# A change to a kernel

A Trainium2 kernel in raw Bass. Each change is traced through the code before it is run; then its result is given, and at the end why.

## The inputs

From the reference program:

~~~python
D_MODEL = 1024
BATCH = 1
SEQ = 256
DEPTH = 2
DEC_BATCH = 8
DEC_SEQ = 8
PAST_LEN = 2048
PAGE_SIZE = 128
MIX_W = D_MODEL
GROUP_W = MIX_W // 4
HEAD_DIM = 64
N_HEADS = GROUP_W // HEAD_DIM
RWKV_DECAY_RANK = 32
RWKV_ICL_RANK = 32
RWKV_GATE_RANK = 64
RWKV_GN_EPS = 64e-5
RWKV_COLS = 3 * GROUP_W + RWKV_DECAY_RANK + RWKV_ICL_RANK + RWKV_GATE_RANK
CONV_K = 4
RG_BLOCKS = N_HEADS
RG_BLOCK_W = GROUP_W // RG_BLOCKS
RG_C = 8.0
RG_COLS = 2 * GROUP_W
GDN_COLS = 4 * GROUP_W + 2 * N_HEADS
GLA_DK = HEAD_DIM // 2
GLA_GATE_RANK = 16
GLA_TAU = 16.0
GLA_COLS = 2 * N_HEADS * GLA_DK + 2 * GROUP_W + GLA_GATE_RANK
IN_COLS = RWKV_COLS + RG_COLS + GDN_COLS + GLA_COLS
D_FF = ((8 * D_MODEL // 3 + 127) // 128) * 128
CHUNK = 64
NORM_EPS = 1e-6
IN_SPLITS = [RWKV_COLS, RWKV_COLS + RG_COLS, RWKV_COLS + RG_COLS + GDN_COLS]
GDN_SPLITS = [3 * GROUP_W, 4 * GROUP_W, 4 * GROUP_W + N_HEADS]
kernel_name = 'hybrid_rwkv7_rglru_gdn_gla_macaron_step'
F32 = jnp.float32
~~~

The reference program's inputs, by name, type and shape:

~~~text
x_prompt: float32 [1, 256, 1024]
x_sample: float32 [8, 8, 1024]
state_rwkv_shift: float32 [2, 8, 896]
state_rwkv_wkv: float32 [2, 8, 4, 64, 64]
state_rglru_conv: float32 [2, 8, 3, 256]
state_rglru_h: float32 [2, 8, 256]
state_gdn_conv: float32 [2, 8, 3, 768]
state_gdn_S: float32 [2, 8, 4, 64, 64]
state_gla_S: float32 [2, 8, 4, 32, 64]
norm_ffn1: float32 [2, 1024]
ffn1_gate: float32 [2, 1024, 2816]
ffn1_up: float32 [2, 1024, 2816]
ffn1_down: float32 [2, 2816, 1024]
norm_mix: float32 [2, 1024]
w_in: float32 [2, 1024, 3224]
w_out: float32 [2, 1024, 1024]
rwkv_mu: float32 [2, 896]
rwkv_w0: float32 [2, 256]
rwkv_w2: float32 [2, 32, 256]
rwkv_a0: float32 [2, 256]
rwkv_a2: float32 [2, 32, 256]
rwkv_g2: float32 [2, 64, 256]
rwkv_k_k: float32 [2, 256]
rwkv_k_a: float32 [2, 256]
rwkv_r_k: float32 [2, 4, 64]
rwkv_ln_w: float32 [2, 256]
rwkv_ln_b: float32 [2, 256]
rg_conv_w: float32 [2, 4, 256]
rg_conv_b: float32 [2, 256]
rg_wa: float32 [2, 4, 64, 64]
rg_ba: float32 [2, 256]
rg_wx: float32 [2, 4, 64, 64]
rg_bx: float32 [2, 256]
rg_lambda: float32 [2, 256]
gdn_conv_w: float32 [2, 4, 768]
gdn_A_log: float32 [2, 4]
gdn_dt_bias: float32 [2, 4]
gdn_norm_w: float32 [2, 64]
gla_g2: float32 [2, 16, 128]
gla_gb: float32 [2, 128]
gla_norm_w: float32 [2, 64]
norm_ffn2: float32 [2, 1024]
ffn2_gate: float32 [2, 1024, 2816]
ffn2_up: float32 [2, 1024, 2816]
ffn2_down: float32 [2, 2816, 1024]
norm_final: float32 [1024]
~~~

## The kernel

This version passes the check below. Parts that the changes do not touch are left out, as marked.

~~~python
from contextlib import ExitStack
import numpy as np
import concourse.bass as bass
from concourse import mybir
F32, F32R, U32 = mybir.dt.float32, mybir.dt.float32r, mybir.dt.uint32
ACT = mybir.ActivationFunctionType
ALU = mybir.AluOpType
D, DEPTH, SEQ, DECB, DECT = 1024, 2, 256, 8, 8
TOK = SEQ + DECB * DECT
GW, HD, NH, DK = 256, 64, 4, 32
CH = 64
NC = TOK // CH
# ... lines 13 to 20 left out
RING = 4
FFN_UNITS = 3 * FT
IN_TILES = 26
# ... lines 24 to 32 left out
T_RW, T_SMALL, T_GDN, T_GLA, T_RG, T_Z, T_GT, T_RGG = 0, 3, 8, 14, 18, 20, 22, 24
# ... lines 34 to 57 left out
    at, out = 0, {}
# ... lines 59 to 67 left out
CST, CSTN = columns([
    ("hones", 128), ("ones", 128), ("tri", 256),
    ("lev", 7 * 64), ("cmask", TOK), ("seqm", 8), ("seqh", 4), ("e6", 1), ("e12", 1), ("gne", 1),
    ("one", 1), ("nf", 8)])
SIN, SINN = columns([("shift", 7 * 8), ("rgc", 2 * 8 * 3), ("h", 2 * 8), ("gc", 6 * 8 * 3)])
SOUT, SOUTN = columns([("shift", 7 * 9), ("rgc", 2 * 9 * 3), ("h", 2 * 9), ("gc", 6 * 9 * 3)])
MST, MSTN = columns([("rw", 2 * NSEQ * 64), ("gdn", 2 * NSEQ * 64), ("gla", NSEQ * 64)])
RWP = 1 + SEQ + DECB * (1 + DECT)
CVP = 3 + SEQ + DECB * (3 + DECT)
MIX_SIGNALS = {
    "padded": ("pads", "rg_pads"), "xm": 7, "lora_in": 1, "lora_mm": 3, "sg": 2, "ra": 2,
# ... lines 79 to 81 left out
    "rw_rows_mm": 3, "rw_rows": 3, "conv": 6, "gdn_act": ("beta", "sp_dt", "cqk", "gsq", "cq", "gdn_rn"),
# ... lines 83 to 85 left out
    "lks": 6, "gla_lev": 7, "gla_take": 14, "lBl": 1, "leB": 1, "lkd": 1, "v_rows_mm": 1, "v_rows": 1, "gla_rows_mm": 1, "gla_rows": 1, "rg_hb": 1,
    "xc": 2, "rg_mm": 2, "rg_gates": 4, "sp_lam": 1, "rg_y": 2, "rg_a": 1, "rg_b2": 1, "rg_b": 1, "rg_h": 2,
    "rg_kept": 1, "rgc_kept": 1, "lS_mm": 1, "lS": 4, "o_ready": 4, "o_hi": 4, "o_lo": 4, "eye0": 1, "eye1": 1, "inv_mm0": 10, "inv_mm1": 10, "XY0": 11, "XY1": 11, "T0": 5, "T1": 5,
    "ltm_read": 1, "across0": 4, "across1": 4,
    "R0_mm": 2, "R0T": 2, "rR_mm": 4, "gR_mm": 4, "rR": 4,
    "gR": 4, "rU_mm": 4, "gU_mm": 4, "rU": 4, "gU": 4, "rM_mm": 4, "gM_mm": 4, "rM": 8, "gM": 8, "gla_out": 1, "out_mm": 1, "silus": 1, "gated1": 1, "gated2": 1,
# ... lines 92 to 98 stand in the diff
        self.sem, self.n, self.given, self.name = ctx.enter_context(nc.semaphore(name)), n, 0, name
    def upto(self, layer, k=None):
        return layer * self.n + (self.n if k is None else k)
# ... lines 102 to 106 left out
        self.sem, self.whole, self.at = whole.sem, whole, at
# ... lines 108 to 114 left out
        self.eng, self.own, self.layer, self.last, self.wait = eng, own, layer, None, wait
    def __call__(self, ins, sig=None):
# ... lines 117 to 122 left out
def program(nc, xT, wts, par, cst, sin, mst, yT, sout, mout):
    with ExitStack() as ctx:
# ... lines 125 to 152 left out
        ps = ctx.enter_context(nc.psum_tensor("ps", [128, 8, 512], F32))
# ... lines 154 to 158 left out
        def C(name, i=0, n=None):
            at, w = CST[name]
            return cs[:, at + i:at + i + (w if n is None else n)]
        PT = "q (p t) -> q p t"
        CP = "q (c p t) -> q c p t"
# ... lines 164 to 167 left out
        rVt, kLt, bLt = (A(u, 640, CP, c=NC, p=2) for u in (18, 20, 22))
# ... lines 169 to 173 left out
        gla = A(43, 1280, "q (k t) -> q k t", k=4)
# ... lines 175 to 177 left out
        xm = A(60, 7 * TOK, PT, p=7)
        sg, cum, Pinv = (A(u, 640, PT, p=2) for u in (67, 69, 71))
        Pprev, kmod, bPi, kPi, kk = (A(u, 640, PT, p=2) for u in (26, 28, 30, 32, 38))
        ra, rsq, rtm = (A(u, 640, PT, p=2) for u in (47, 49, 40))
# ... lines 182 to 190 left out
        lVt = A(75, 640, CP, c=NC, p=2)
        lkt = A(77, 320, "q (c p t) -> q c p t", c=NC, p=2)
        lkd, ltm, lmin = (A(u, 320) for u in (79, 24, 25))
        lE = [A(73, 320), A(66, 320)]
        lB = lnt[:]
# ... lines 196 to 221 left out
        chain_l = chain[:, 1024:1280].rearrange("q (c v) -> q c v", c=4)
# ... lines 223 to 229 left out
        half = [slice(0, 64), slice(64, 128)]
        I64 = [lev[half[b], 0, :] for b in range(2)]
        def seqs(v, pad, first=0, n=DECT):
            at = (pad + SEQ) if pad else SEQ
            flat = v[..., at:at + DECB * (DECT + pad)]
            if len(v.shape) == 2:
                return flat.rearrange("q (s t) -> q s t", s=DECB)[:, :, first:first + n]
            return flat.rearrange("q p (s t) -> q p s t", s=DECB)[:, :, :, first:first + n]
        def chunked(v):
            return v.rearrange("q p (c t) -> q c p t", c=NC)
        def splits(layer, first, count, split, eng):
            with eng.Fori(0, count // RING) as i:
                for k in range(RING):
                    split(layer, first + k, i)
            for k in range(count // RING * RING, count):
                split(layer, first + k)
# ... lines 246 to 251 left out
        def banks(bank, runs, w=64):
            lo, hi = runs
            flat = ps[:, bank:bank + 3, :].rearrange("q b t -> q (b t)") if bank <= 5 else \
                ps[:, bank:8, :].rearrange("q b t -> q (b t)")
# ... lines 256 to 268 stand in the diff
        def chunks_of(level):
            return NC if level <= 2 else DEC
        def pairs_of(v, level):
            return v.rearrange("q (p c) s -> q p (c s)", p=2)[:, :, 0:chunks_of(level) * CH]
        def products_of(level):
            if level == 5:
                return ps[:, 2, :].rearrange("q (p t) -> q p t", p=2)
            return ps[:, 2:4, 0:chunks_of(level) * CH]
# ... lines 277 to 283 left out
        v_step, a_step, g_step = signal("v_step", V_STEPS), signal("a_step", A_STEPS), signal("g_step", G_STEPS)
# ... lines 285 to 291 left out
        S = {}
# ... lines 293 to 304 left out
        def on(eng, layer, s, k=None):
# ... lines 306 to 357 left out
        def _(pe):
# ... lines 359 to 380 left out
            def norm_sums(layer, which):
                on(pe, layer, "sq_sum", which + 1)
                pe.matmul(ps[:, 7, 0:TOK], C("ones"), nsq[:, 0, :], start=True, stop=True).then_inc(sum_mm.sem, 1)
# ... lines 384 to 421 left out
            def ffn(layer, f):
# ... lines 423 to 475 left out
            def each(fn, chunks=range(NC)):
# ... lines 477 to 481 left out
            def cht(v, c, p, b):
                return v[half[b], p, c * CH:(c + 1) * CH]
            def lora(layer):
                on(pe, layer, "lora_in")
                lo = P("lora", 0, 256)
                for rows, bank in ((slice(0, 32), 4), (slice(32, 64), 6), (slice(64, 128), 2)):
                    if bank == 2:
                        on(pe, layer, in_read, RING)
                    for p in range(2):
                        ins = pe.matmul(ps[:, bank + p, 0:TOK], lo[rows, p * 128:p * 128 + 128], xm[rows, 6, :], start=True, stop=True)
                    put(ins, "lora_mm")
            def ones64(b):
                return C("hones")[half[b], 64 * b:64 * b + 64]
            def rw_sums(layer):
                on(pe, layer, "sg")
                on(pe, layer, "kk_sq")
                for p in range(2):
                    for b in range(2):
                        ins = pe.matmul(ps[half[b ^ p], 4 + p, 0:TOK], ones64(b), rsq[half[b], p, :], start=True, stop=True)
                put(ins, "kk_sum")
            def rk_sums(layer):
# ... lines 503 to 509 stand in the diff
                    return pe.matmul(ps[half[b], three_banks[c // 2], ((c % 2) * 2 + p) * 128:][:, 0:128],
                                     cht(src, c, p, b), rhs[half[b], c, p].rearrange("q k t -> q (k t)"),
                                     start=True, stop=True)
                put(each(f), name)
            def rw_products(layer):
# ... lines 515 to 517 left out
                on(pe, layer, "bPi")
                on(pe, layer, "kPi")
                on(pe, layer, "rw_gc")
                on(pe, layer, "kk_rn")
                products(bPi, kkr, (2, 3, 6), "rw_pairs")
                products(kPi, kkr, (4, 5, 7), "rw_pairs")
            def to_rows(src, bank, name):
                def f(c, p, b):
                    return pe.matmul(ps[half[b ^ p], bank + p, c * CH:c * CH + CH], cht(src, c, p, b), I64[b], start=True, stop=True)
                put(each(f), name)
            def rw_rows(layer):
                on(pe, layer, "rw_pairs_read")
                to_rows(xm[:, 4:6], 2, "rw_rows_mm")
                to_rows(kPi, 4, "rw_rows_mm")
                to_rows(bPi, 6, "rw_rows_mm")
            def gdn_sums(layer):
                on(pe, layer, "gsq")
                on(pe, layer, "Gc")
                for k in range(4):
                    for b in range(2):
                        ins = pe.matmul(ps[half[b ^ k % 2], 4 + k, 0:TOK], ones64(b), gsq[half[b], k, :], start=True, stop=True)
                put(ins, "gdn_sum")
            def gdn_decay(layer):
                on(pe, layer, "gcum")
                on(pe, layer, "rw_rows")
# ... lines 543 to 552 left out
            def gdn_base(layer):
# ... lines 554 to 556 left out
                for c in range(NC):
                    for b in range(2):
                        ins = pe.matmul(ps[half[b], 4, 2 * c:2 * c + 2], small[R, c * CH:(c + 1) * CH], sel[R, :, 64 * b], start=True, stop=True)
# ... lines 560 to 574 left out
            def gla_level(layer, l):
# ... lines 576 to 581 left out
                kk_, qq_ = (gla[:, 1, :], gla[:, 0, :]) if l == 0 else (lks[l % 2], lqs[l % 2])
                for c in range(NC if l <= 3 else DEC):
                    for h in range(NH):
                        r = slice(DK * h, DK * h + DK)
                        t = slice(c * CH, (c + 1) * CH)
                        ins = pe.matmul(ps[half[h % 2], 4 + h // 2, t], kk_[r, t], qq_[r, t], start=True, stop=True)
                put(ins, "gla_lev")
            def gla_rows(layer):
                on(pe, layer, "lkd")
                on(pe, layer, "rg_gates")
                for c in range(NC):
                    for h in range(NH):
                        r = slice(DK * h, DK * h + DK)
                        ins = pe.matmul(ps[half[h % 2], 6 + h // 2, c * DK:c * DK + DK],
                                        lkd[r, c * CH:(c + 1) * CH], lev[r, 0, DK * (h % 2):DK * (h % 2) + DK], start=True, stop=True)
                put(ins, "gla_rows_mm")
            def gla_values(layer):
                on(pe, layer, "gdn_rows")
                to_rows(gla[:, 2:4], 6, "v_rows_mm")
            def rg_gate(layer, g):
                if g == 0:
                    on(pe, layer, "R0T")
                    on(pe, layer, "xc")
                else:
                    on(pe, layer, "rg_gates", 2)
# ... lines 607 to 610 left out
            def inverse_unit(p, c, at):
                return ps[at, 2 + p, c * CH:c * CH + CH]
            def last_unit(p, c, rows, at):
                return ps[rows, 2, p * 256 + c * CH + at:p * 256 + c * CH + at + 32]
            def inverse_t(layer, g, l):
                on(pe, layer, f"XY{g}", 2 * l)
                if l == 1:
                    on(pe, layer, "rw_rows" if g == 0 else "XY0")
                for c in range(chunks_of(l)):
                    for p in range(2):
                        m = NC * p + c
                        for b in range(2):
                            if l == 5:
                                first, second = quarter[2 * b], quarter[2 * b + 1]
                                ins = pe.matmul(last_unit(p, c, second, 0), low[g][first, p, c, 32:64], X[g][first, m, 0:32],
# ... lines 626 to 629 left out
            def inverse_y(layer, g, l):
# ... lines 631 to 633 left out
                for c in range(chunks_of(l)):
                    for p in range(2):
                        m = NC * p + c
                        for b in range(2):
                            if l == 5:
                                first, second = quarter[2 * b], quarter[2 * b + 1]
                                ins = pe.matmul(last_unit(p, c, first, 32), Tm[g][second, m, 0:32], Y[g][second, m, 32:64],
# ... lines 641 to 646 left out
            def decode_products(layer, g):
                if g == 0:
                    on(pe, layer, "v_rows")
# ... lines 650 to 658 left out
                            ins = pe.matmul(out[half[b ^ p], p, :, t], (Mrw, Mgdn)[g][half[b], p, 1 + q, :], rhs, start=True, stop=True)
                put(ins, "R0_mm")
            def recurrences(layer):
# ... lines 662 to 670 stand in the diff
                    return ps[half[b], R_BANK[g], (c == DEC) * 128 + p * 64:(c == DEC) * 128 + p * 64 + 64]
                def r_products(c):
                    for g in range(2):
# ... lines 674 to 677 left out
                        for cc in ((0, DEC) if c == 0 else (c,)):
                            for p in range(2):
                                for b in range(2):
                                    o = at_r(g, cc, p, b)
                                    if cc == DEC:
                                        ins = pe.matmul(o, dec_out[g][half[b], 0, p, :], I64[b], start=True, stop=(g == 1))
                                    elif cc:
                                        a_ = kkr[half[b], cc, p, 0, :] if g == 0 else cht(kbe, cc, p, b)
                                        ins = pe.matmul(o, a_, chain_of[g][half[b], cc, p, :], start=True, stop=(g == 1))
                                    if g == 0:
                                        ins = pe.matmul(o, CD[half[b], cc, p, 0, :], rVt[half[b], cc, p, :], start=(cc == 0), stop=True)
# ... lines 689 to 691 left out
                    for p in range(2):
                        for b in range(2):
                            o = ps[half[b], M_BANK[0], p * 64:p * 64 + 64]
                            pe.matmul(o, kLt[half[b], c, p, :], rVt[half[b], c, p, :], start=(p == 0), stop=False, skip_group_check=True)
                            if c:
                                pe.matmul(o, I64[b], chain_of[0][half[b], c, p, :], start=False, stop=False, skip_group_check=True)
                def u_products(c):
# ... lines 699 to 701 left out
                    for g in range(2):
                        on(pe, layer, ("rR", "gR")[g], c + 1)
                        for cc in ((0, DEC) if c == 0 else (c,)):
                            for p in range(2):
                                for b in range(2):
                                    rhs = bvt[half[b], 0, p, :] if g and cc == 0 else RR[g][half[b], cc, p, :]
                                    ins = pe.matmul(at_r(g, cc, p, b), Y[g][half[b], NC * p + cc], rhs, start=True, stop=True)
                        put(ins, ("rU_mm", "gU_mm")[g])
                def m_products(c):
                    for g in ((1, 0) if c == DEC - 1 else (0, 1)):
                        on(pe, layer, ("rU", "gU")[g], c + 1)
                        for p in range(2):
                            for b in range(2):
                                o = ps[half[b], M_BANK[g], p * 64:p * 64 + 64]
                                if g == 0:
                                    ins = pe.matmul(o, bLt[half[b], c, p, :], UU[0][half[b], c, p, :], start=False, stop=True,
                                                    skip_group_check=True)
                                else:
                                    ins = pe.matmul(o, gkdt[half[b], c, p, :], UU[1][half[b], c, p, :], start=True, stop=True)
# ... lines 721 to 738 stand in the diff
                def gla_within():
                    on(pe, layer, in_read)
                    for c in range(NC):
                        for p in range(2):
                            for b in range(2):
                                into(2, c, p, b, lVt[half[b], c, p, :], At[half[b], p, c, :])
                def gla_states():
# ... lines 746 to 752 stand in the diff
                    on(pe, layer, "lS")
                    for c in range(1, DEC):
                        for p in range(2):
                            for b in range(2):
                                r = slice(DK * (2 * p + b), DK * (2 * p + b) + DK)
                                ins = into(2, c, p, b, chain_l[r, c, :], lqe[r, c * CH:(c + 1) * CH])
# ... lines 759 to 832 left out
            def out_part(layer, n):
# ... lines 834 to 836 left out
                ks = ((2, 3), (4, 5), (0, 1), (6, 7))[n]
# ... lines 838 to 967 left out
        def _(act):
            def split_hi(layer, n, i=0):
# ... lines 970 to 972 left out
                act.activation(wh[:, s, :], raw_of(layer, n), ACT.Copy).then_inc(hi_ready.sem, 1)
            def first_split():
                split_hi(0, 0)
                act.wait_ge(norms_in.sem, 16)
                for k in range(KT):
                    act.wait_ge(x_in[k // 2].sem, 16)
                    act.activation(xh[:, k, :], x[:, k, :], ACT.Copy, scale=P("n1", k)).then_inc(xh_ready.sem, 1)
# ... lines 980 to 985 left out
            def norm_split(layer, which, name):
                if which < 2:
                    act.preload_act_table_set("natural_log_exp_and_others")
                for k in range(KT):
# ... lines 990 to 992 left out
                    act.activation(xh[:, k, :], x[:, k, :], ACT.Copy, scale=P(name, k)).then_inc(xh_ready.sem, 1)
# ... lines 994 to 1001 left out
            def ffn(layer, f):
                base = f * FFN2
                def gate(m, i):
                    t = layer * 2 * FT + f * FT + i * 2 + m
                    act.wait_ge(gs_ready.sem, t + 1)
                    act.activation(gus[:, m, :], gus[:, m, :], ACT.Silu).then_inc(sil_ready.sem, 1)
                    split_hi(layer, base + RING + 2 * m + 1, i)
                    act.wait_ge(act_ready.sem, t + 1)
                    at = bass.ds(i * 2 + m, 1)
                    act.activation(hid_h[:, at, :].rearrange("q a t -> q (a t)"), gus[:, m, :], ACT.Copy).then_inc(hh_ready.sem, 1)
                    split_hi(layer, base + RING + 2 * m + 2, i)
                with act.Fori(0, FT // 2) as i:
                    for m in range(2):
                        gate(m, i)
                splits(layer, base + 2 * FT + RING + 1, min(FT - 1, (DEPTH - layer) * UNITS - RING - base - 2 * FT) - 1, split_hi, act)
            for layer in range(DEPTH):
                st = Steps(act, a_step, layer, plain)
                def say(ins, name):
                    return st(ins, S[name])
                def fetch(dst, src, sem, of=layer):
                    act.dma_start(dst, src[bass.ds(of, 1), :, :].rearrange("a q n -> (a q) n")).then_inc(sem.sem, 16)
# ... lines 1023 to 1025 left out
                def inverse_t(g, l):
                    on(act, layer, f"inv_mm{g}", 2 * l - 1)
                    dst, src = pairs_of(Tm[g], l), products_of(l)
                    if l > 1:
                        dst, src = halves(dst, 1 << l, 0), halves(src, 1 << l, 0)
                    say(act.activation(dst, src, ACT.Copy), f"T{g}")
                def across(g, l):
# ... lines 1033 to 1036 left out
                    st(act.activation(Yx[g][half[1], 0:n], Y[g][half[0], NC:NC + n], ACT.Copy))
                    say(act.activation(Yx[g][half[0], 0:n], Y[g][half[1], NC:NC + n], ACT.Copy), f"across{g}")
# ... lines 1039 to 1041 left out
                def eye(g):
                    if g == 0:
                        act.wait_ge(lo_ready.sem, layer * UNITS + IN0 + LATE)
                    say(act.activation(Y[g], lev[:, 0, :].unsqueeze(1).broadcast_to([128, 10, CH]), ACT.Copy), f"eye{g}")
                def pieces(p):
                    return ((half[0], half[1]), (half[1], half[0])) if p else ((slice(0, 128), slice(0, 128)),)
                def home(dst, bank, name=None):
                    for p in range(2):
                        for to, at in pieces(p):
# ... lines 1051 to 1056 stand in the diff
                            st(act.activation(dst[to, k, :], ps[at, 4 + k, 0:TOK], ACT.Ln, bias=C("e12")[to]))
                    st.settle()
                def decode_out(g):
                    on(act, layer, "R0_mm", g + 1)
                    home(dec_out[g], 6, "R0T")
# ... lines 1062 to 1076 left out
                def r_evac(name, dst, c):
                    n = 2 if c == 0 else 1
                    on(act, layer, name + "_mm", c + 1)
                    say(act.activation(both(dst, c), ps[:, R_BANK[0], 0:n * 128].rearrange("q (c p t) -> q c p t", c=n, p=2), ACT.Copy), name)
                def m_evac(c):
                    on(act, layer, "rM_mm", c + 1)
                    t_ = c * CH + CH - 1
# ... lines 1084 to 1120 left out
                act.wait_ge(S["xm"].sem, S["xm"].upto(layer, 1))
# ... lines 1122 to 1156 left out
                for p in range(2):
                    say(act.activation(rw_g[:, p, :], ps[:, 2 + p, 0:TOK], ACT.Copy), "rw_gc")
# ... lines 1159 to 1161 left out
                say(act.activation(lnt[R, :], lnt[R, :], ACT.Ln, bias=C("one")[R]), "sp_dt")
                say(act.activation(tiny[:, 11:13], tiny[:, 11:13], ACT.Ln, bias=C("one")), "sp_lam")
                say(act.activation(ltm, ltm, ACT.Ln, bias=C("one")), "gla_ln")
                ahead(8)
                ahead(9)
# ... lines 1167 to 1173 stand in the diff
                home(bLt, 6, "rw_rows")
                act.wait_ge(S["Gb_mm"].sem, S["Gb_mm"].upto(layer))
                for p in range(2):
                    say(act.activation(Gb[:, p, :], ps[:, 6 + p, 0:TOK], ACT.Copy), "Gb")
# ... lines 1178 to 1211 left out
                say(act.activation(kq[:, :, :, 1, :], chunked(cq[:, 0:2, :]), ACT.Copy), "kq_q")
# ... lines 1213 to 1218 left out
                on(act, layer, "gdn_rows_mm", 2)
                home(gkdt, 6, "gdn_rows")
                on(act, layer, "gdn_rows_mm", 1)
# ... lines 1222 to 1228 stand in the diff
                ahead(21)
                ahead(22)
                decode_out(0)
# ... lines 1232 to 1246 left out
                say(act.activation(lB, lB, ACT.Exp, scale=1.0 / GLA_TAU), "leB")
# ... lines 1248 to 1250 left out
                say(act.activation(lkt[:].rearrange("q c p t -> q p c t"),
                                   ps[:, 6:8, 0:NC * DK].rearrange("q p (c t) -> q p c t", c=NC), ACT.Copy), "gla_rows")
# ... lines 1253 to 1313 left out
            for n, k in enumerate((KT - 1, *range(KT - 1))):
                act.wait_ge(x_new.sem, DEPTH * 24 - KT + n + 1)
                act.activation(nsq[:, k, :], x[:, k, :], ACT.Square).then_inc(sq_ready.sem, 1)
                if k in (0, 1):
                    act.wait_ge(sq_ready.sem, DEPTH * 24 + n + 1)
                    act.activation(x[:, k, :], x[:, k, :], ACT.Copy, scale=C("nf", k, 1)).then_inc(a_step.sem, 1)
            act.wait_ge(sum_mm.sem, DEPTH * 3 + 1)
            act.activation(lnt[:], ps[:, 7, 0:TOK], ACT.Ln, bias=C("e6"), scale=1.0 / D).then_inc(a_step.sem, 1)
            act.wait_ge(a_step.sem, DEPTH * A_STEPS + 3)
# ... lines 1323 to 1326 left out
        def _(ve):
            tt, ts, stt = ve.tensor_tensor, ve.tensor_scalar, ve.scalar_tensor_tensor
# ... lines 1329 to 1332 left out
            def add(k, scale):
                stt(x[:, k, :], ps[:, k, 0:TOK], scale, x[:, k, :], ALU.mult, ALU.add).then_inc(x_new.sem, 1)
# ... lines 1335 to 1340 left out
            def norm_low(layer, which, name, adds=None):
# ... lines 1342 to 1346 left out
                for k in range(KT):
                    ve.wait_ge(xh_ready.sem, layer * 24 + which * KT + k + 1)
                    stt(xl[:, k, :], x[:, k, :], P(name, k), xh[:, k, :].bitcast(F32), ALU.mult, ALU.subtract).then_inc(xl_ready.sem, 1)
# ... lines 1350 to 1356 left out
            def ffn(layer, f):
                base = f * FFN2
                split_lo(layer, base + RING)
                apart(ve, rstd_ready, rstd_ready.upto(layer, 2 * f + 1))
                def gate(m, i):
                    t = layer * 2 * FT + f * FT + i * 2 + m
                    ve.wait_ge(unit_used.sem, layer * UNITS + i * RING + base + 2 * m + 2)
                    tt(gus[:, m, :], ps[:, 2 * m, 0:TOK], rstd[:], ALU.mult).then_inc(gs_ready.sem, 1)
                    tt(gus[:, 2 + m, :], ps[:, 2 * m + 1, 0:TOK], rstd[:], ALU.mult).then_inc(gu_read.sem, 1)
                    ve.wait_ge(sil_ready.sem, t + 1)
                    ve.wait_ge(gu_read.sem, t + 1)
                    tt(gus[:, m, :], gus[:, m, :], gus[:, 2 + m, :], ALU.mult).then_inc(act_ready.sem, 1)
                    split_lo(layer, base + RING + 2 * m + 1, i)
                    ve.wait_ge(hh_ready.sem, t + 1)
                    at = bass.ds(i * 2 + m, 1)
                    tt(hid_l[:, at, :].rearrange("q a t -> q (a t)"), gus[:, m, :],
                       hid_h[:, at, :].rearrange("q a t -> q (a t)").bitcast(F32), ALU.subtract).then_inc(hl_ready.sem, 1)
                    split_lo(layer, base + RING + 2 * m + 2, i)
                with ve.Fori(0, FT // 2) as i:
                    for m in range(2):
                        gate(m, i)
                splits(layer, base + 2 * FT + RING + 1, min(FT - 2, (DEPTH - layer) * UNITS - RING - base - 2 * FT) - 1, split_lo, ve)
            for layer in range(DEPTH):
                st = Steps(ve, v_step, layer, plain)
                def say(ins, name):
                    return st(ins, S[name])
                def evac(m):
                    ve.wait_ge(unit_used.sem, layer * UNITS + IN0 + m + 1)
                    src = ps[:, m if m < RING else m % 2, 0:TOK]
# ... lines 1386 to 1544 left out
                def take(l):
# ... lines 1546 to 1551 left out
                    for p in range(2):
                        dst, pick = At[:, p, 0:nch, :], lev[:, l, :].bitcast(U32).unsqueeze(1).broadcast_to([128, nch, CH])
                        src = ps[:, 4 + p, 0:nch * CH].rearrange("q (c t) -> q c t", c=nch)
                        if l > 1:
                            dst, pick, src = (halves(v, 1 << (l - 1), 1) for v in (dst, pick, src))
                        say(ve.copy_predicated(dst, pick, src), "gla_take")
                def gla_diff(l):
                    s, n = 1 << (l - 1), (TOK if l <= 3 else SEQ)
                    v = lB[:, 0:n].rearrange("q (g t) -> q g t", t=2 * s)
# ... lines 1561 to 1565 left out
                def gla_reads(l):
# ... lines 1567 to 1570 left out
                    q_, e_, o_ = (halves(v, 1 << (l - 1), 1) if l > 1 else v for v in (gla[:, 0, 0:n], lE[l % 2][:, 0:n], lqs[l % 2][:, 0:n]))
                    say(tt(o_, q_, e_, ALU.mult), "lqs")
                def gla_last():
                    gl = list(last_minus(lkd, lB, False))
                    st(gl[0]); say(gl[1], "lBl")
                def gla_ends():
                    on(ve, layer, "leB")
                    st(tt(lqe, gla[:, 0, :], lB, ALU.mult))
                    say(tt(lkd, gla[:, 1, :], lkd, ALU.mult), "lkd")
                def gla_chain():
                    on(ve, layer, "lS_mm")
                    ve.wait_ge(state_in.sem, layer * 32 + 32)
# ... lines 1583 to 1592 stand in the diff
                    on(ve, layer, "KQ_mm")
                    on(ve, layer, "Gc")
                    say(ts(tiny[:, 0:4], P("ba", 0, 4), 0.5, None, ALU.mult), "rg_hb")
# ... lines 1596 to 1600 left out
                    for j in range(2):
                        wk, k = P("rgcw", 2 * (CONV - 1) + j), CONV - 1
                        st(stt(xc[:, j, 0:SEQ], rgp[:, j, k:k + SEQ], wk, rcv[:, j, 0:SEQ], ALU.mult, ALU.add))
                        say(stt(seqs(xc[:, j, :], 0), seqs(rgp[:, j, :], 3, k), wk, seqs(rcv[:, j, :], 3), ALU.mult, ALU.add), "xc")
                def rg_steps():
# ... lines 1606 to 1611 left out
                    st(stt(ri[:], ri[:], 1.0, xc[:], ALU.add, ALU.mult))
# ... lines 1613 to 1624 left out
                def rg_enter():
# ... lines 1626 to 1632 left out
                    first = seqs(rgb, 0, 0, 1).rearrange("q p s t -> q p (s t)")
# ... lines 1634 to 1650 left out
                def inverse(g, l):
# ... lines 1652 to 1656 left out
                    else:
# ... lines 1658 to 1660 left out
                        for p in range(2):
                            dst, src = Y[g][:, NC * p:NC * p + n, :], products_of(l)[:, p, :].rearrange("q (c s) -> q c s", c=n)
# ... lines 1663 to 1676 left out
                def g_r(c):
                    at = DEC if c == 0 else c
                    first = 128 if c == 0 else 0
# ... lines 1680 to 1686 left out
                    say(ve.tensor_copy(dst, ps[:, R_BANK[1], 0:n * 128].rearrange("q (c p t) -> q c p t", c=n, p=2)), "gU")
                def g_m(c):
# ... lines 1689 to 1691 left out
                    for p in range(2):
                        dst = chain_of[1][:, c + 1, p, :] if c + 1 < DEC else Mgdn[:, p, 0, :]
                        src = ps[:, M_BANK[1], p * 64:p * 64 + 64]
# ... lines 1695 to 1913 left out
            for k in range(2, KT):
                stt(x[:, k, :], x[:, k, :], C("nf", k, 1), ps[:, 0, 0:TOK], ALU.mult, ALU.mult).then_inc(x_new.sem, 1)
        @block.gpsimd
        def _(gp):
            for layer in range(DEPTH):
                st = Steps(gp, g_step, layer, apart)
                def say(ins, name):
                    return st(ins, S[name])
# ... lines 1922 to 1940 left out
                def edge(buf, pad, name, dims):
                    st(gp.memset(buf[:, :, 0:pad], 0.0))
                    src = si[:, SIN[name][0]:SIN[name][0] + SIN[name][1]].rearrange("q (k s t) -> q k s t", k=dims, s=DECB)
# ... lines 1944 to 2030 left out
def constants(norm_final):
    c = np.zeros((128, CSTN), np.float32)
    def put(name, a):
        at, n = CST[name]
        c[:, at:at + n] = np.asarray(a, np.float32).reshape(-1, n)
    q, j = np.arange(128), np.arange(64)
    same = (q[:, None] // 64 == q[None, :] // 64)
    put("hones", same)
    put("ones", np.ones((128, 128)))
    s, t = (q % 64)[:, None], j[None, :]
    block = s // DECT == t // DECT
    put("tri", np.stack([s < t, s <= t, (s < t) & block, (s <= t) & block], 1).reshape(128, -1))
# ... lines 2043 to 2046 left out
    put("lev", np.stack(lev, 1).reshape(128, -1))
    tok = np.arange(TOK)
    put("cmask", np.tile(np.where(tok < SEQ, tok % CH, (tok - SEQ) % DECT) != 0, (128, 1)))
    put("seqm", (q % 64)[:, None] // DECT == np.arange(DECB)[None])
    put("seqh", (q % 32)[:, None] // DECT == np.arange(DECB // 2)[None])
    for name, v in (("e6", 1e-6), ("e12", 1e-12), ("gne", GNE), ("one", 1.0)):
        put(name, np.full((128, 1), v))
    at, n = CST["nf"]
    c[:, at:at + n] = norm_final.reshape(KT, 128).T
# ... lines 2056 to 2063 stand in the diff
    def cols(w):
        return w.reshape(KT, 128, -1, 128).transpose(2, 1, 0, 3).reshape(-1, 128, 1024)
    wts = []
    for l in range(L):
        def ffn(n):
            g, u = cols(i[f"ffn{n}_gate"][l]), cols(i[f"ffn{n}_up"][l])
            return [np.stack([g, u], 1).reshape(-1, 128, 1024), i[f"ffn{n}_down"][l].reshape(FT, 128, 1024)]
        w = i["w_in"][l]
        tw = np.zeros((D, IN_TILES * 128), np.float32)
        for m, at in enumerate(TILE_COL):
            if at is not None:
                tw[:, m * 128:m * 128 + 128] = w[:, at:at + 128]
# ... lines 2076 to 2082 stand in the diff
        at, n = PAR[name]
        par[:, :, at:at + n] = a.reshape(L, 128, n)
    for name, key in (("n1", "norm_ffn1"), ("nm", "norm_mix"), ("n2", "norm_ffn2"), ("mu", "rwkv_mu"), ("w0", "rwkv_w0"),
                      ("a0", "rwkv_a0"), ("kk", "rwkv_k_k"), ("ka", "rwkv_k_a"), ("lnw", "rwkv_ln_w"), ("lnb", "rwkv_ln_b"),
                      ("rgcb", "rg_conv_b"), ("ba", "rg_ba"), ("bx", "rg_bx"), ("lam", "rg_lambda"), ("gb", "gla_gb")):
        put(name, tiles(i[key]))
    put("rk", tiles(i["rwkv_r_k"].reshape(L, GW)))
    for name, key in (("rgcw", "rg_conv_w"), ("gcw", "gdn_conv_w")):
        put(name, tiles(i[key]).transpose(0, 2, 1, 3))
    for name, key in (("gnw", "gdn_norm_w"), ("glw", "gla_norm_w")):
        put(name, np.concatenate([i[key], i[key]], 1))
    for name, key in (("alog", "gdn_A_log"), ("dtb", "gdn_dt_bias")):
        par[:, 32:32 + NH, PAR[name][0]] = i[key]
    put("lora", np.concatenate([i["rwkv_w2"], i["rwkv_a2"], i["rwkv_g2"]], 1))
    par[:, 64:80, PAR["glag"][0]:PAR["glag"][0] + 128] = i["gla_g2"]
    for h in range(NH):
        at = PAR["glag"][0] + 64 * h
        par[:, h, at:at + 64] = par[:, 32 + h, at:at + 64] = 1
    for name, key in (("wa", "rg_wa"), ("wx", "rg_wx")):
        for h in range(NH):
            b, p = h % 2, h // 2
            at = PAR[name][0] + 64 * p
            par[:, 64 * b:64 * b + 64, at:at + 64] = i[key][:, h]
    def rows(a, k, n):
        return a.reshape(L, DECB, n, k, 128).transpose(0, 4, 3, 1, 2).reshape(L, 128, -1)
    sin = np.concatenate([rows(i["state_rwkv_shift"], 7, 1), rows(i["state_rglru_conv"], 2, 3), rows(i["state_rglru_h"], 2, 1),
                          rows(i["state_gdn_conv"], 6, 3)], 2)
    mst = np.zeros((L, 128, MSTN), np.float32)
    for name, a in (("rw", i["state_rwkv_wkv"].transpose(0, 1, 2, 4, 3)), ("gdn", i["state_gdn_S"]), ("gla", i["state_gla_S"])):
        at, n = MST[name]
        p = n // NSEQ // 64
        full = np.zeros((L, 128, p, NSEQ, 64), np.float32)
        full[:, :, :, 1:] = a.reshape(L, DECB, p, 128, 64).transpose(0, 3, 2, 1, 4)
        mst[:, :, at:at + n] = full.reshape(L, 128, n)
    return dict(xT=xT, wts=wts, par=par, cst=constants(i["norm_final"]), sin=sin, mst=mst)
def take_back(r):
# ... lines 2119 to 2121 left out
    def small_of(name, k, n):
        at, w = SOUT[name]
        a = so[:, :, at:at + w].reshape(L, 128, k, NSEQ, n).transpose(0, 3, 4, 2, 1).reshape(L, NSEQ, n, k * 128)
        return a[:, :, 0] if n == 1 else a
    def matrix_of(name, dk):
# ... lines 2127 to 2133 stand in the diff
                 + [c(s[:, :1]) for s in st] + [c(s[:, 1:]) for s in st])
def kernel(**inputs):
    import concourse.bacc as bacc
# ... lines 2137 to 2139 left out
    arrays = {k: np.ascontiguousarray(v) for k, v in lay_out(inputs).items()}
    r = run_bass_kernel_spmd(nc, [arrays], core_ids=[0])
    return take_back(r.results[0])
~~~

## The check

Each version is built for the chip and then run in the instruction-level simulator with its race detector on. The run must end, and the outputs must be finite and agree with the reference within bounds. A version can fail by a data race, a semaphore race, a deadlock, NaN or inf, wrong values, a read of memory that it has not written, or a refusal by the build. The simulator fills memory that was never written with NaN and refuses most reads of bytes that still belong to an earlier tile.

## Change 1, to the kernel above

~~~diff
--- before.py
+++ after.py
@@ -92,7 +92,7 @@
     "hcen": 1, "yo": 1, "ysq0": 1, "ysq1": 1, "ysq2": 1, "cent_mm": 1, "cent_read": 1, "yrs": 3, "var_mm": 3, "VM": 4, "dec_mm": 3,
     "dec_decay": 3, "var_read": 3, "dec_add": 5, "sq_sum": 3,
 }
-V_STEPS, A_STEPS, G_STEPS = 102, 56, 14 + 3 * 6
+V_STEPS, A_STEPS, G_STEPS = 102, 52, 14 + 3 * 6
 G_ALL = DEPTH * G_STEPS - 6
 class Signal:
     def __init__(self, ctx, nc, name, n=1):
@@ -256,13 +256,14 @@
             return flat[:, lo * w:hi * w].rearrange("q (u t) -> q u t", u=hi - lo)
         flat = ps[:].rearrange("q b t -> q (b t)")
         hcen = A(78, 128)
-        OUT_AT = {2: 0, 0: 1024, 1: 1664}
-        R_BANK, M_BANK, LS_AT = (7, 6), (5, 6), 4 * 512 + 256
+        OUT_AT = {(2, 0): 0, (2, 1): 512, (0, 0): 1024, (0, 1): 1536, (1, 0): 1856, (1, 1): 2176}
+        R_BANK, M_BANK, LS_AT = (7, 6), (5, 6), (1344, 1408, 1472, 2496)
         VAR_BANK, CENTER_BANK = {1: 0, 0: 3, 2: 6}, 6
+        PAIRS = ((1, 0), (0, 1))
         PIECES = ((0, 0), (0, 1), (1, 0), (1, 1), (2, 0))
         quarter = [slice(32 * j, 32 * j + 32) for j in range(4)]
         def mixed(g):
-            return flat[:, OUT_AT[g]:OUT_AT[g] + 640].rearrange("q (p t) -> q p t", p=2) if g < 2 else ps[:, 0:2, 0:TOK]
+            return flat[:, OUT_AT[1, 0]:OUT_AT[1, 0] + 640].rearrange("q (p t) -> q p t", p=2) if g == 1 else ps[:, 2 - g:4 - g, 0:TOK]
         def halves(v, w, k):
             axes = "q c" if len(v.shape) == 3 else "q"
             return v.rearrange(f"{axes} (g s) -> {axes} g s", s=2 * w)[..., k * w:k * w + w]
@@ -503,7 +504,8 @@
                 on(pe, layer, "rw_rows")
                 on(pe, layer, "rkr")
                 for p in range(2):
-                    ins = pe.matmul(ps[:, 4 + p, 0:TOK], C("hones"), rtm[:, p, :], start=True, stop=True)
+                    for b in range(2):
+                        ins = pe.matmul(ps[half[b ^ p], 4 + p, 0:TOK], ones64(b), rtm[half[b], p, :], start=True, stop=True)
                 put(ins, "rk_sum")
             def products(src, rhs, three_banks, name):
                 def f(c, p, b):
@@ -662,9 +664,10 @@
                 on(pe, layer, "gla_rows")
                 begun = set()
                 def into(g, c, p, b, lhs, rhs, first=0, n=CH):
-                    at = OUT_AT[g] + p * (TOK if g < 2 else 512) + c * CH + first
-                    key = (at // 512, b)
-                    ins = pe.matmul(flat[half[b], at:at + n], lhs, rhs, start=key not in begun, stop=True, skip_group_check=True)
+                    at = OUT_AT[g, p] + c * CH + first
+                    to = b if g == 1 else b ^ p
+                    key = (at // 512, to)
+                    ins = pe.matmul(flat[half[to], at:at + n], lhs, rhs, start=key not in begun, stop=True, skip_group_check=True)
                     begun.add(key)
                     return ins
                 def at_r(g, c, p, b):
@@ -721,18 +724,20 @@
                         put(ins, ("rM_mm", "gM_mm")[g])
                 def known(c):
                     for g in range(2):
-                        for p in range(2):
+                        for p in PAIRS[g]:
                             for b in range(2):
                                 if c == DEC:
                                     into(g, c, p, b, I64[b], dec_out[g][half[b], 1, p, :])
                                 elif c:
                                     into(g, c, p, b, chain_of[g][half[b], c, p, :], kkr[half[b], c, p, 1, :] if g == 0 else cht(qe, c, p, b))
-                                if g == 0:
+                        if g == 0:
+                            for p in PAIRS[g]:
+                                for b in range(2):
                                     into(g, c, p, b, rVt[half[b], c, p, :], CD[half[b], c, p, 1, :])
                 def updated(c):
                     for g in range(2):
                         on(pe, layer, ("rU", "gU")[g], 1 if c == DEC else c + 1)
-                        for p in range(2):
+                        for p in PAIRS[g]:
                             for b in range(2):
                                 ins = into(g, c, p, b, UU[g][half[b], c, p, :], (BE if g == 0 else KQ)[half[b], c, p, 1, :])
                     return ins
@@ -746,7 +751,7 @@
                     for h in range(NH):
                         b, p, r = h % 2, h // 2, slice(DK * h, DK * h + DK)
                         for c in range(DEC):
-                            ins = pe.matmul(flat[r, LS_AT + c * 64:LS_AT + c * 64 + 64], lkt[half[b], c, p, :], lVt[half[b], c, p, :],
+                            ins = pe.matmul(flat[r, LS_AT[c]:LS_AT[c] + 64], lkt[half[b], c, p, :], lVt[half[b], c, p, :],
                                             start=True, stop=True)
                     put(ins, "lS_mm")
                 def gla_between():
@@ -1051,6 +1056,9 @@
                             d, n = dst[to, :, p, :], dst.shape[1]
                             ins = act.activation(d, ps[at, bank + p, 0:n * CH].rearrange("q (c t) -> q c t", c=n), ACT.Copy)
                             say(ins, name) if name and to is half[1] else st(ins)
+                def rows_of(dst, bank, name):
+                    say(act.activation(dst.rearrange("q c p t -> q p c t"),
+                                       ps[:, bank:bank + 2, 0:TOK].rearrange("q p (c t) -> q p c t", c=NC), ACT.Copy), name)
                 def log_sums(dst, n):
                     for k in range(n):
                         for to, at in pieces(k % 2):
@@ -1167,7 +1175,7 @@
                 ahead(10)
                 eye(0)
                 on(act, layer, "rw_rows_mm", 1)
-                home(rVt, 2, "rw_rows")
+                rows_of(rVt, 2, "rw_rows")
                 on(act, layer, "rw_rows_mm", 2)
                 home(kLt, 4, "rw_rows")
                 on(act, layer, "rw_rows_mm", 3)
@@ -1222,7 +1230,7 @@
                 home(bvt, 4, "gdn_rows")
                 ahead(20)
                 on(act, layer, "v_rows_mm")
-                home(lVt, 6, "v_rows")
+                rows_of(lVt, 6, "v_rows")
                 inverse_t(1, 2)
                 across(1, 2)
                 gla_scale(1)
@@ -1583,10 +1591,10 @@
                     for c in range(DEC):
                         dst = chain_l[:, c + 1, :] if c + 1 < DEC else Mgla[:, 0, :]
                         if c:
-                            say(stt(dst, chain_l[:, c, :], lB[:, c * CH + CH - 1:c * CH + CH], flat[:, LS_AT + c * 64:LS_AT + c * 64 + 64],
+                            say(stt(dst, chain_l[:, c, :], lB[:, c * CH + CH - 1:c * CH + CH], flat[:, LS_AT[c]:LS_AT[c] + 64],
                                     ALU.mult, ALU.add), "lS")
                         else:
-                            say(ve.tensor_copy(dst, flat[:, LS_AT:LS_AT + 64]), "lS")
+                            say(ve.tensor_copy(dst, flat[:, LS_AT[0]:LS_AT[0] + 64]), "lS")
                         st.settle()
                 def rg_conv():
                     ve.wait_ge(S["rg_pads"].sem, S["rg_pads"].upto(layer))
@@ -2056,8 +2064,16 @@
     return c
 def tiles(a):
     return np.moveaxis(a.reshape(*a.shape[:-1], -1, 128), -1, -2)
+def crossed(a, ks, axis):
+    a = np.moveaxis(np.array(a), axis, 0)
+    for k in ks:
+        a[k * 128:k * 128 + 128] = np.concatenate([a[k * 128 + 64:k * 128 + 128], a[k * 128:k * 128 + 64]])
+    return np.moveaxis(a, 0, axis)
+CROSSED_IN = (T_RW + 7, T_GLA + 3, T_GT + 1)
 def lay_out(i):
     i = {k: np.asarray(v) for k, v in i.items()}
+    for key, ks in (("rwkv_mu", (5,)), ("rwkv_ln_w", (1,)), ("rwkv_ln_b", (1,)), ("rwkv_g2", (1,)), ("state_rwkv_shift", (5,))):
+        i[key] = crossed(i[key], ks, i[key].ndim - 1)
     L = DEPTH
     x = np.concatenate([i["x_prompt"][0], i["x_sample"].reshape(-1, D)])
     xT = x.T.reshape(KT, 128, TOK).transpose(1, 0, 2)
@@ -2076,7 +2092,7 @@
         b0 = GDN0 + 4 * GW
         for at, src, n in ((0, b0, NH), (32, b0 + NH, NH), (64, GLA_GD, 16)):
             tw[:, T_SMALL * 128 + at:T_SMALL * 128 + at + n] = w[:, src:src + n]
-        wts += ffn(1) + [cols(tw), cols(i["w_out"][l])] + ffn(2)
+        wts += ffn(1) + [cols(crossed(tw, CROSSED_IN, 1)), cols(crossed(i["w_out"][l], (1, 7), 0))] + ffn(2)
     wts = np.concatenate(wts)
     par = np.zeros((L, 128, PARN), np.float32)
     def put(name, a):
@@ -2127,7 +2143,7 @@
         at, w = MST[name]
         p = w // NSEQ // 64
         return mo[:, :, at:at + w].reshape(L, 128, p, NSEQ, 64).transpose(0, 3, 2, 1, 4).reshape(L, NSEQ, NH, dk, 64)
-    st = [small_of("shift", 7, 1), matrix_of("rw", 64).transpose(0, 1, 2, 4, 3), small_of("rgc", 2, 3), small_of("h", 2, 1),
+    st = [crossed(small_of("shift", 7, 1), (5,), 2), matrix_of("rw", 64).transpose(0, 1, 2, 4, 3), small_of("rgc", 2, 3), small_of("h", 2, 1),
           small_of("gc", 6, 3), matrix_of("gdn", 64), matrix_of("gla", DK)]
     c = np.ascontiguousarray
     return tuple([c(y[:SEQ].reshape(1, SEQ, D)), c(y[SEQ:].reshape(DECB, DECT, D))]
~~~

### Trace

1. The hunks in order.
- `A_STEPS` goes from 56 to 52.
- `OUT_AT` is keyed by (group, pair), `LS_AT` becomes a tuple, `PAIRS` is new, and `mixed` follows the layout (PSUM banks 0 to 4).
- `rk_sums` splits one 128-row matmul into two 64-row ones.
- `into` uses `to = b ^ p` for groups 0 and 2.
- `known` and `updated` walk `PAIRS`, and `known` issues the CD products after the chain products.
- `gla_states` writes `LS_AT[c]`.
- New ACT helper `rows_of` replaces `home` for `rVt` and `lVt`.
- `gla_chain` reads `LS_AT[c]`.
- On the host, `crossed` swaps halves in mu, ln weights, g2, shift state, three input tiles and two blocks of `w_out`, and swaps the shift output back.

2. Step count. `home` runs p=0 with one piece and p=1 with two: three instructions, of which only the one with `to is half[1]` says the name. `rows_of` is one instruction, with one `say`. Two calls replaced give 2*(3-1)=4 fewer, and 56-4=52. The named signals stay at one per call: `"rw_rows": 3` is still met by `rVt`, `kLt` and `bLt`, and `"v_rows": 1` by `lVt`. The count closes.

3. PSUM columns, with TOK=320, CH=64, NC=5 and the decode chunk at index 4.
- (2,0): 0..320, bank 0. (2,1): 512..832, bank 1.
- (0,0): 1024..1344, bank 2. (0,1): 1536..1856, bank 3.
- (1,0): 1856..2176. Chunks start at 1856, 1920, 1984, 2048, 2112, so the bank edge 2048 falls between chunks 2 and 3.
- (1,1): 2176..2496, bank 4.
- LS: 1344, 1408, 1472 (ending at 1536, bank 2) and 2496..2560 (bank 4).

Nothing overlaps and no matmul crosses a bank. `mixed(0)` is `ps[:, 2:4, 0:TOK]`, `mixed(2)` is `ps[:, 0:2, 0:TOK]`, and `mixed(1)` starts at 1856 with pair stride 320. All three match.

4. Does `into` give each bank and half exactly one clear? `key = (at // 512, to)` now uses the output half. If `known(0)` is the first call to write group 0, `PAIRS[0]` gives p=1 first: b=0 writes half 1 of bank 3 with start, and b=1 writes half 0 with start. Then p=0 starts bank 2, on the same condition. In `updated(0)` group 1, p=0 at 1856 finds bank 3 begun; its bits there are clear, so it overwrites, and p=1 at 2176 starts bank 4, if no earlier call has begun it. At a middle trip, c=3, (1,0) is at 2048 in a bank 4 that is already begun, on clear columns. At c=4, (0,1) is 1792 and (1,0) is 2112, both in range. The Trainium skill's PSUM page says a write without the first flag overwrites where the bit is clear and adds where it is set; each half is two whole quadrants, so the key matches the clear's region. Using `b` in the key would name the wrong half for p=1, but the code uses `to`.

5. Does reordering `known` break a sum? Previously chain then CD per (p,b); now all chain products then all CD products. For a given destination the first write still precedes the second, on one engine whose matmuls complete in program order. The first write of each bank half carries start, whichever it is. This closes for values.

6. Row tiles. Crossed pair 1 sends row half 0 to output half 1 in bank 3, while group 1 pair 0 sends row half 0 to output half 0 in the same bank. The PSUM page warns that different row tiles must not write one bank and quadrant together. Within `known`, group 0 ends with p=0 (bank 2) before group 1 begins with p=0 (bank 3), so two bank-2 products stand between. `updated` has the same order. The layout visibly separates them; chip timing beyond that is not shown.

7. `LS_AT` now puts three chunks in bank 2 with `start=True`. Suspicion: can these clear bits of an open sum in (0,0)? If `gla_states` ran between `known(0)` and `updated(0)`, the latter would overwrite at 1024. If it runs before the first `known`, the start in `into` clears bits and not data, so the lS results survive. The calling order lies in lines 759 to 832, which are left out. `on(pe, layer, "gla_rows")` stands at the head of `recurrences`, the wait that produces `lkt`, which fits `gla_states` running early, but this does not prove it.

8. A related question: DVE reads LS in bank 2 after `lS_mm`, and `known(0)` writes bank 2. If no wait on `lS` separates them, the two engines meet in one bank. The printed wait is `on(pe, layer, "lS")` in `gla_between`; the place of that call, and of any wait before `known`, is unseen. The old code had the same exposure in bank 4, but only from `known(1)` or the decode chunk on, since old (1, p=1, c=0) was at 1984. So the bank 2 exposure is new. Bank 2 also holds the inverse's last products, and whether their evacuation is awaited before `gla_states` is likewise in unseen lines. This stays open.

9. The rwkv value path. The v1 tile arrives crossed, so xm tile 5 half b holds head 2+(1-b). `to_rows` sends half b to `half[b ^ 1]`, the natural half of that head, so a straight copy gives natural `rVt`. The operand is `[128, 2, 5, 64]` on both sides, legal for ScalarE reading PSUM, the same form as the printed `gla_rows` copy. For `lVt`, `gla[:, 2:4]` with tile T_GLA+3=17 is v1, and the same argument holds.

10. The output side. `into` writes group 0 pair 1 crossed. `rk_sum` pair 1 writes `half[b ^ p]` from `ones64(b)`, so the head's scalar lands beside its crossed value. g2, lnw and lnb block 1 are crossed on the last axis before `par` is built. For gla, T_GT+1=23 is the second gate tile, and `glw` repeats one 64 vector, so it needs no crossing. `w_out` blocks 1 and 7 match `ks` (0,1) and (6,7). Groups 1 and rg are not crossed.

11. Is T_RW+7 really v1? `T_SMALL` is 3 and `T_GDN` is 8, so the seven rwkv tiles are 0..2 and 4..7. `TILE_COL` is left out. ACT waits on `xm` at 1, which suits lora coming first and v1 last, at 7. Mu block 5 and shift block 5 are columns 640..767, v1 by `3 * GROUP_W`. The output shift is crossed back on axis 2 of `[L, NSEQ, 896]`. `crossed` copies with `np.array` and builds the concatenation before assigning, so nothing aliases.

12. The new `rk_sums` operands: `ones64(b)` and `rtm[half[b], p, :]` share a row half, the output has 64 partitions from 0 or 64, N=320 is within a bank, and one `put` follows the last. `rw_sums` issues the same form, and `rkr` is awaited before.

13. Variance. `VAR_BANK[0]` = 3 now falls on (0,1) and part of (1,0). The old bank 3 also held group 0 columns (1536..1664) and group 1 columns, so old correctness already required both to be read before group 0's variance there. Bank 0 for group 1 meets group 2 as before.

14. Weighing. Values, counts, layout and the host permutation all close where printed. The riskiest access is lS in bank 2: its columns close on `LS_AT`, and its order against `known(0)`, the DVE reads and the inverse's reads rests on unseen calls. The failures possible there are wrong values or a bank race. Nothing printed reaches a failure, so the forecast is a pass with that reserve.

Verdict before the run: it passes the check (chance of passing: 70 in 100).

### Result

The version failed with a data race.

~~~text
PsumBankConflict: PSUM bank conflict (core 0): PE WRITE(ps) and the earlier PE WRITE(ps) both use PSUM bank 3, partitions 0-31, and nothing orders them: the earlier instruction is PE instruction #3185 and engine PE is only synchronized with PE instructions through #3151. PSUM collision: two Tensor Engine matmuls from different row tiles (stationary operands at SBUF partitions 64 and 0, tiling mode 64x64) write the same PSUM bank quadrant (partitions 0-63 and 0-63) without ordering. The PE array runs different row tiles of one tiling mode concurrently; on trn2 this is NRT error 1004 (PSUM_COLLISION) at 4 or more fp32 columns per matmul and silently wrong sums at 1-2 columns.
Prior Instruction I-2679 :  PE Matmult out=[dt.float32@ps_set+1536:[[4096, 64], [1, 64]]] in=[dt.float32@ar_set+1641792:[[25600, 64], [1, 64]], dt.float32@ar_set+1658304:[[25600, 64], [1, 64]]] start_tensor_calc=False stop_tensor_calc=True tile_size=(64, 64) tile_position=(64, 0) 
Current Instruction I-2683 :  PE Matmult wait:S[gU]>=1 out=[dt.float32@ps_set+1856:[[4096, 64], [1, 64]]] in=[dt.float32@ar_set+10304:[[25600, 64], [1, 64]], dt.float32@ar_set+21120:[[25600, 64], [1, 64]]] start_tensor_calc=False stop_tensor_calc=True tile_size=(64, 64) tile_position=(0, 0) 
~~~

## Trying a fix

The earlier write, I-2679, is at column 1536 from rows 64 to partitions 0-63: `into` for group 0, pair 1, chunk 0, b=1, where `to = b ^ p` is 0. The current one, I-2683 with `gU>=1`, is `updated(0)` for group 1, pair 0, b=0: column 1856, rows 0, the same bank 3 and half. Two bank 2 products between them do not order them; trace step 6 named this meeting but let it pass. The new `OUT_AT` caused it by putting crossed (0, 1) beside straight (1, 0). Both meet again in later chunks and in `known`, so one wait would not do. A repair must give crossed and straight outputs separate banks. Swapping group 0's pairs would need a reversed view in `mixed`. Instead (0, 0) and group 1 share banks 2 and 3, and (0, 1) takes bank 4, with the lS products in the gaps.

~~~diff
--- before.py
+++ after.py
@@ -257,6 +257,6 @@
         flat = ps[:].rearrange("q b t -> q (b t)")
         hcen = A(78, 128)
-        OUT_AT = {(2, 0): 0, (2, 1): 512, (0, 0): 1024, (0, 1): 1536, (1, 0): 1856, (1, 1): 2176}
-        R_BANK, M_BANK, LS_AT = (7, 6), (5, 6), (1344, 1408, 1472, 2496)
+        OUT_AT = {(2, 0): 0, (2, 1): 512, (0, 0): 1024, (0, 1): 2048, (1, 0): 1408, (1, 1): 1728}
+        R_BANK, M_BANK, LS_AT = (7, 6), (5, 6), (1344, 2368, 2432, 2496)
         VAR_BANK, CENTER_BANK = {1: 0, 0: 3, 2: 6}, 6
         PAIRS = ((1, 0), (0, 1))
@@ -264,5 +264,6 @@
         quarter = [slice(32 * j, 32 * j + 32) for j in range(4)]
         def mixed(g):
-            return flat[:, OUT_AT[1, 0]:OUT_AT[1, 0] + 640].rearrange("q (p t) -> q p t", p=2) if g == 1 else ps[:, 2 - g:4 - g, 0:TOK]
+            at, w = OUT_AT[g, 0], OUT_AT[g, 1] - OUT_AT[g, 0]
+            return flat[:, at:at + 2 * w].rearrange("q (p t) -> q p t", p=2)[:, :, 0:TOK]
         def halves(v, w, k):
             axes = "q c" if len(v.shape) == 3 else "q"
~~~

Banks 0, 2 and 3 now hold only straight outputs, banks 1 and 4 only crossed ones, so no two `into` products of 64 rows meet from different row tiles. Columns close: 1024-1344, lS to 1408, group 1 to 2048, (0, 1) to 2368, lS to 2560; no chunk crosses a bank. The risk is bank 4, which `known(0)` now writes: its order against the lS reads, and the variance writes, rest on unseen calls. Chance of passing: 72 in 100.

The patched version passed the check.

The run confirms that the patch removes the conflict and that its column layout works in the check; it was not run on a chip. It cures the fault: outputs placed crossed and straight no longer share a bank, and no wait is added. The text before the run says that a repair must use separate banks. That is too strict: a wait at each meeting that covers the earlier matmul would also order the writes. The patch keeps the whole change, but gives up leaving bank 4 alone in `known(0)`. `PAIRS` stays, and this cure does not rest on it. The layout and `mixed` were tested only together. No further place shows.

## Why change 1 failed

The rule is in the message, and the Trainium skill's PSUM page agrees: different row tiles may not write one bank at the same time, and software must order them. Before the change `into` sent row half b to output half b for groups 0 and 1, so these products did not meet from two row tiles. Whether this pair overlaps on a chip is not run: the same-tile product between them and the `gU` wait may keep them apart.

The trace in hindsight. Step 6 went wrong. It found the exact pair of layouts, quoted the row-tile warning, then let it go with "two bank-2 products stand between" and "The layout visibly separates them". Spacing in the queue was taken for ordering. The message says that the PE array runs different row tiles of one tiling mode concurrently.

The printed `updated` shows only `on(pe, layer, ("rU", "gU")[g], ...)`, a wait on the operand's evacuation, which need not cover the group 0 products just issued.

What step 6 says of group 1 beginning within `known` in bank 3 holds for chunks 1 and 2. At c=0 group 1 writes nothing there, and the meeting that the message reports is in `updated(0)`, which step 4 had already worked through with 1856 in bank 3.

Step 14 is false for the same reason where it says "Nothing printed reaches a failure": the layout, `into` and `updated` that make the fault were all printed. The open doubt of steps 7 and 8, lS in bank 2, which step 14 ranked as the riskiest access, is not what failed. The patched version keeps chunk 0 of lS in bank 2 and moves chunks 1 and 2 to bank 4, so its pass does not test the failing version's placement of those two, and it settles nothing about a chip.

To carry over. When a change crosses some matmul outputs between partition halves, list for each PSUM bank and 32-partition quadrant the row tiles that write it. Two different row tiles of one tiling mode there need a wait or an explicit drain that covers the earlier matmul, or separate banks or quadrants; unrelated matmuls between them do not count as a wait.
